# A change to a kernel

A Trainium2 kernel in Tile. Each change is traced through the code before it is run; then its result is given, and at the end why.

## The inputs

From the reference program:

~~~python
D_MODEL = 1024
BATCH = 1
SEQ = 512
DEPTH = 2
GRID_W = 64
CTX_LEN = 256
RWKV_WIDTH = D_MODEL // 2
HEAD_DIM = 64
RWKV_HEADS = RWKV_WIDTH // HEAD_DIM
LORA_W = 64
LORA_A = 64
LORA_G = 128
DECAY_SCALE = 0.606531
GN_EPS = 6.4e-4
RWKV_COLS = 3 * RWKV_WIDTH + 2 * LORA_W + 2 * LORA_A + LORA_G
RWKV_SPLITS = (RWKV_WIDTH, 2 * RWKV_WIDTH, 3 * RWKV_WIDTH, 3 * RWKV_WIDTH + LORA_W, 3 * RWKV_WIDTH + 2 * LORA_W,
               3 * RWKV_WIDTH + 2 * LORA_W + LORA_A, 3 * RWKV_WIDTH + 2 * LORA_W + 2 * LORA_A)
HYENA_WIDTH = D_MODEL // 2
HYENA_COLS = 3 * HYENA_WIDTH
FILTER_BANDS = 16
FILTER_EMB = 1 + 2 * FILTER_BANDS
FILTER_HIDDEN = 64
HYENA_MIN_DECAY = math.log(1e-2) / 1.5
HYENA_MAX_DECAY = math.log(1e-2) / 0.3
GATE_COLS = 2 * D_MODEL
PROJ_COLS = RWKV_COLS + HYENA_COLS + GATE_COLS
N_EXPERTS = 16
N_GROUPS = 4
EXPERTS_PER_GROUP = N_EXPERTS // N_GROUPS
TOP_K = 2
D_EXPERT = D_MODEL
MOE_BLOCK = 128
ALPHA = (2 * DEPTH) ** 0.25
LN_EPS = 1e-5
~~~

The reference program's inputs, by name, type and shape:

~~~text
x: float32 [1, 512, 1024]
c: float32 [1, 1024]
ctx: float32 [1, 256, 1024]
c_ctx: float32 [1024]
w_mod: float32 [2, 1024, 6144]
b_mod: float32 [2, 6144]
w_in: float32 [2, 1024, 5504]
rwkv_mu: float32 [2, 1920]
rwkv_w0: float32 [2, 2, 512]
rwkv_w2: float32 [2, 2, 64, 512]
rwkv_a0: float32 [2, 2, 512]
rwkv_a2: float32 [2, 2, 64, 512]
rwkv_g2: float32 [2, 128, 512]
rwkv_k_k: float32 [2, 512]
rwkv_k_a: float32 [2, 512]
rwkv_r_k: float32 [2, 512]
rwkv_lnx_g: float32 [2, 512]
rwkv_lnx_b: float32 [2, 512]
hy_conv_w: float32 [2, 3, 1536]
hy_conv_b: float32 [2, 1536]
hy_f_w1: float32 [2, 33, 64]
hy_f_b1: float32 [2, 64]
hy_f_w2: float32 [2, 64, 64]
hy_f_b2: float32 [2, 64]
hy_f_w3: float32 [2, 64, 64]
hy_f_b3: float32 [2, 64]
hy_f_wout: float32 [2, 64, 512]
hy_freq: float32 [2, 64]
hy_bias: float32 [2, 512]
w_branch: float32 [2, 2, 512, 1024]
w_out: float32 [2, 1024, 1024]
ln_g: float32 [2, 2, 1024]
ln_b: float32 [2, 2, 1024]
w_router: float32 [1024, 16]
router_bias: float32 [16]
w_gate: float32 [2, 16, 1024, 1024]
w_up: float32 [2, 16, 1024, 1024]
w_down: float32 [2, 16, 1024, 1024]
~~~

## The kernel

This version passes the check below. Parts that the changes do not touch are left out, as marked.

~~~python
import math
from contextlib import ExitStack
import numpy as np
import concourse.bass as bass
from concourse import mybir
F32 = mybir.dt.float32
F32R = mybir.dt.float32r
I32 = mybir.dt.int32
AF = mybir.ActivationFunctionType
ALU = mybir.AluOpType
AX = mybir.AxisListType
PSUM = bass.MemoryType.PSUM
DRAM = bass.MemoryType.DRAM
DS = 0.606531
ALPHA = 4.0 ** 0.25
LN_EPS = 1e-5
GN_EPS = 6.4e-4
NTOK, NCTX, NLAT = 768, 256, 512
RAW = 5, 10
AHEAD = 2, 2
CAPS = ([96] + [256] + [192] + [160] * 3 + [96] * 4 + [64] * 6, [96] + [192] + [128] + [96] * 5 + [64] * 8)
TURN = ([((0,),), ((2,), (11, 10)), ((1,), (13, 12)), ((3,), (6,)), ((4,), (7,)), ((5,), (8,)), ((9,),), ((15, 14),)],
        [((0,),), ((15, 14),), ((1,), (13, 12)), ((2,), (3,)), ((4,), (5,)), ((6,), (7,)), ((11, 10),), ((9, 8),)])
LATE = 1, 99
COMB = (2, 4)
XLO = (1, 3), ()
EARLY_V = ()
HH = [slice(0, 512), slice(512, 1024)]
SOME, YB, YW = 1, 1, (3, 2)
XG, XB = (3, 4), (2, 3)
FIN = (2, 3, 4, 5, 0, 1), (2, 3, 4, 5)
GMR = 6, 6
ACT_BUFS = 5, 4
GATES, NPI, NPM = (10, 6), (1, 1), (3, 3)
MODS = (0, 1, 2, 3), ()
RAWB, GSB = (3, 4), (2, 2)
def most_overflow(caps, slots, most):
    seen = {}
    def go(r, n, left):
        if r < 1:
            return 0
        key = (r, n, left)
        if key not in seen:
            best = 0
# ... lines 45 to 56 left out
NOVF = (most_overflow(CAPS[0], 2 * NTOK, NTOK), most_overflow(CAPS[1], 2 * NLAT, NLAT))
def rows_of(l):
    base, q, first = {}, 0, 0
    cut = max(0, len(TURN[l]) - LATE[l])
    for i, group in enumerate(TURN[l]):
        first = q if i == cut else first
        for ranks in group:
            for j, r in enumerate(ranks):
                base[r] = 128 * q + 64 * j
            q += -(-CAPS[l][ranks[0]] // 128)
    return [base[r] for r in range(16)], q, first
NSB = tuple(rows_of(l)[1] for l in range(2))
P_BMOD, P_MU, P_W0, P_A0, P_KK, P_KA, P_RK, P_CW, P_CB, P_HB, P_LG, P_LB, P_NG, P_NB = 0, 48, 63, 71, 79, 83, 87, 91, 127, 139, 143, 147, 151, 159
NPAR = 167
IO_BLK, IO_THR, IO_TOK, IO_UP, IO_CAP, IO_TRI = 192, 232, 240, 248, 376, 440
CON_COLS = (("ident", 128), ("maskR", 384), ("scan", 512), ("cols", 6), ("i16", 256), ("bones", 128), ("sel4", 2))
def perm_channels():
    out = []
    for jp in range(2):
        for hf in range(2):
            for m in range(2):
                h = 2 * (2 * jp + m) + (1 - hf)
                out += list(range(64 * h, 64 * h + 64))
    return np.array(out)
# ... lines 81 to 94 left out
def shape_constants():
    C = {}
# ... lines 97 to 112 left out
    C["sel4"] = np.tile(np.concatenate([np.eye(2), np.eye(2), np.zeros((28, 2))], 0), (4, 1))
# ... lines 114 to 147 left out
class Rwkv:
    def __init__(self, tc, nc, C, pools, emit_ctx=True):
        self.tc, self.nc, self.C = tc, nc, C
        self.pools = pools
        self.emit_ctx = emit_ctx
    RING = 2
    AHEAD = 1
    CD = 0
    def ring(self, pool, i):
        for d in range(2):
            self.PT[d, i] = pool.tile([128, 8, 65], F32, name=f"P{d}{i}", tag=f"P{d}{i}")
            self.TT[d, i] = pool.tile([128, 2, 4, 2, 192], F32, name=f"T{d}{i}", tag=f"T{d}{i}")
    def setup(self):
        pool = self.pools['st']
        for i in range(1, self.RING):
            self.ring(pool, i)
        self.W = pool.tile([128, 16, 32], F32, name="W", tag="W")
        self.Us = [pool.tile([128, 2, 2, 4, 192], F32, name=f"U{i}", tag=f"U{i}") for i in range(self.RING)]
        self.PB, self.SB = [[pool.tile([128, 4, 128], F32, name=f"{n}{d}", tag=f"{n}{d}") for d in range(2)] for n in ("PB", "SB")]
    def fill(self, d, i):
        nc, C = self.nc, self.C
        nc.gpsimd.memset(self.PT[d, i][:, :, 0 if d == 0 else 64], 1.0)
        t = self.TT[d, i]
        idn = lambda h: C['ident'][64*h:64*h+64, None, None, 64*h:64*h+64].to_broadcast([64, 2, 4, 64])
        nc.scalar.copy(t[0:64, :, :, 0, 0:64], idn(0))
        nc.scalar.copy(t[64:128, :, :, 1, 128:192], idn(1))
        if not self.emit_ctx:
            nc.gpsimd.memset(t[64:128, :, :, 0, 64:128], 0.0)
            nc.gpsimd.memset(t[0:64, :, :, 1, 64:128], 0.0)
    def zeros(self):
        ms = self.nc.gpsimd.memset
        for d in range(2):
            for t in (self.PB[d], self.SB[d]):
                ms(t[0:64, :, 64:128], 0.0)
                ms(t[64:128, :, 0:64], 0.0)
        ms(self.W[:, :, 16:32], 0.0)
        if not self.emit_ctx:
            for t in self.Us:
                ms(t[0:64, :, :, :, 64:128].rearrange("p d c j x -> p (d c j) x"), 0.0)
                ms(t[64:128, :, :, :, 0:64].rearrange("p d c j x -> p (d c j) x"), 0.0)
    def front(self, B, d, i):
# ... lines 189 to 194 left out
        rkk = w.tile([128, 3, 4, 128], F32, name="rkk", tag="rkk")
        nc.sync.dma_start(rkk, C['rkk'][pr])
        rT, kT, kkT = rkk[:, 0], rkk[:, 1], rkk[:, 2]
        tw = w.tile([128, 4, 128], F32, name="tw", tag="tw")
        ta = w.tile([128, 4, 128], F32, name="ta", tag="ta")
        for (dst, wt, src, b) in ((tw, C['w2'], C['lw'], C['w0h']), (ta, C['a2'], C['la'], C['a0h'])):
            ps = pl['psl'].tile([128, 4, 128], F32, name="psl", tag="psl")
# ... lines 202 to 212 left out
        P = self.PT[d, i % self.RING]
        o = 1 if d == 0 else 0
        nc.scalar.activation(P[:, :, o:o+64], cum, AF.Exp, scale=-DS/2)
        iP = w.tile([128, 4, 128], F32, name="iP", tag="iP")
# ... lines 217 to 219 left out
        def jct(ap):
            return ap.rearrange("p j (c t) -> p j c t", t=64)
        def od(ap):
            return ap if d == 0 else ap[:, :, :, ::-1]
        TT = self.TT[d, i % self.RING]
        T = [TT[:, c] for c in range(2)]
# ... lines 226 to 235 left out
        kkiP, kiP, g, an = w.tile([128, 4, 128], F32, name="kkiP", tag="kkiP"), iP, w.tile([128, 4, 128], F32, name="g", tag="g"), ta
# ... lines 237 to 241 left out
        lo, hi = slice(0, 64), slice(64, 128)
# ... lines 243 to 247 left out
    def back(self, B, d, i):
# ... lines 249 to 252 left out
        for c in range(2):
            for jp in range(2):
                pE = pl['psm'].tile([128, 2, 256], F32, name="pE", tag="psm")
                pO = pl['psm'].tile([128, 2, 256], F32, name="pO", tag="psm")
# ... lines 257 to 267 left out
                M = C['maskR'][:, d]
# ... lines 269 to 290 left out
    def inverse(self, B):
        nc, C, pl = self.nc, self.C, self.pools
        U = B['U']
# ... lines 294 to 297 left out
        def fv(flat, off, dims):
            return bass.AP(tensor=flat.tensor, offset=flat[:, off:].offset, ap=[list(flat.ap[0])] + [[s, n] for s, n in dims])
        flat = lambda t: t.rearrange("p a b -> p (a b)")
        D = ip.tile([128, 16, 16], F32, name="D", tag="D")
        for i in range(2):
            S = ip.tile([128, 16, 32], F32, name="S", tag="S", bufs=2)
# ... lines 304 to 312 left out
        X = ip.tile([128, 16, 16], F32, name="X", tag="X")
        Df, Xf = flat(D), flat(X)
        tt(Xf, Df, C['i16'], ALU.add)
        tmp = ip.tile([128, 512], F32, name="tmp", tag="tmp")
        Tv = ip.tile([128, 64], F32, name="Tv", tag="Tv")
# ... lines 318 to 337 left out
        XF = ip.tile([128, 16, 32], F32, name="XF", tag="S", bufs=2)
        for a in range(2):
            nc.scalar.activation(XF[:, :, 16 * a:16 * a + 16], X, AF.Copy, scale=cols[:, 4 + a:5 + a])
        Z = ip.tile([128, 16, 32], F32, name="Z", tag="Z")
        nc.vector.transpose(Z.rearrange("p h (a t) -> p t h a", a=2), XF)
        ZT = ip.tile([128, 16, 32], F32, name="ZT", tag="ZT")
        nc.vector.transpose(ZT, Z)
        W = self.W
        psm = pl['psi']
        half = lambda h: slice(64 * h, 64 * h + 64)
        def psi(n, name):
            t = [psm.tile([128, 16, n], F32, name=name, tag=f"psi{h}") for h in range(pl['npi'])]
            return [t[0], t[-1]]
# ... lines 351 to 366 left out
        ZT = ip.tile([128, 16, 32], F32, name="ZT", tag="ZT")
        nc.vector.transpose(ZT, Z)
        WT = ip.tile([128, 16, 32], F32, name="WT", tag="S", bufs=2)
# ... lines 370 to 387 left out
    def new(self, n):
        fp = n
        bp = (1 - n) if n < 2 else 5 - (n - 2)
        return dict(T={}, P={}, K2={}, pr=(fp, bp))
    def load_V(self, d, chunk, R):
        nc, C = self.nc, self.C
        V = C['Vr' if d else 'Vd'][chunk]
        nc.sync.dma_start(R[64:128, :, 0, :], V[64:128])
        nc.sync.dma_start(R[0:64, :, 1, :], V[0:64])
    def start(self):
        nc = self.nc
        self.R = {}
        for d, ch in ((0, 0), (1, 3)):
            R = self.pools['R'].tile([128, 4, 2, 64], F32, name=f"R{d}", tag=f"R{d}")
            nc.vector.memset(R[0:64, :, 0, :], 0.0)
            nc.vector.memset(R[64:128, :, 1, :], 0.0)
            self.load_V(d, ch, R)
            self.R[d] = R
        self.seen = set()
    def order(self, d):
        return list(range(12)) if d == 0 else [3, 2, 1, 0] + list(range(11, 3, -1))
    def chain(self, B, step, n):
        nc, C, pl = self.nc, self.C, self.pools
        for d in range(2):
# ... lines 412 to 416 left out
            R = self.R[d]; T = B['T'][d][c]; U = B['U'][:, d, c]; P = B['P'][d]
# ... lines 418 to 420 left out
            pA = pl['psC'].tile([128, 2, 4, 64], F32, name="pA", tag=f"cA{x}")
            pB = pl['psC'].tile([128, 4, 128], F32, name="pB", tag=f"cB{x}")
# ... lines 423 to 427 left out
            PB, SB = self.PB[d], self.SB[d]
# ... lines 429 to 449 left out
            if not last:
                Rn = pl['R'].tile([128, 4, 2, 64], F32, name=f"R{d}", tag=f"R{d}")
# ... lines 452 to 457 left out
            if emit:
                Y = C['Y'][:, chunk if self.emit_ctx else chunk - 4]
# ... lines 460 to 466 left out
    def early(self):
# ... lines 468 to 470 left out
        self.K2 = [pool.tile([128, 2, 4, 2, 2, 64], F32, name=f"K2{i}", tag=f"K2{i}") for i in range(2)]
# ... lines 472 to 479 left out
    def run(self):
        self.setup()
        B = self.B
# ... lines 483 to 500 left out
    def chain2(self, B, n):
        for step in range(2):
            self.chain(B, step, n)
def f32(ap):
    return ap.bitcast(F32)
class Kern:
    def __init__(self, tc, A, dbg=None):
        self.tc, self.nc, self.A = tc, tc.nc, A
        self.dbg = dbg or {}
        self.stop = self.dbg.get("stop")
    def hilo(self, hi, lo, src, engine=None):
        self.nc.scalar.copy(hi, src)
        (engine or self.nc.vector).tensor_tensor(lo, src, f32(hi), ALU.subtract)
    def mm3(self, out, lh, ll, rh, rl, first, last):
        mm = self.nc.tensor.matmul
        mm(out, lh, rh, start=first, stop=False)
        mm(out, lh, rl, start=False, stop=False)
        mm(out, ll, rh, start=False, stop=last)
    def dump(self, name, ap):
        if name in self.A:
            self.nc.sync.dma_start(self.A[name], ap)
    def run(self):
        with ExitStack() as st:
            self.g = st.enter_context(self.tc.tile_pool(name="glob", bufs=1))
            self.dr = st.enter_context(self.tc.tile_pool(name="dr", bufs=1, space=DRAM))
            self.x_st = st.enter_context(ExitStack())
            self.setup()
            for l in range(2):
                self.layer(l)
                if self.stop and self.stop[1] == l:
                    break
    def gt(self, shape, name, dtype=F32):
        return self.g.tile(shape, dtype, name=name, tag=name)
    def dt_(self, shape, name, dtype=F32):
        return self.dr.tile(shape, dtype, name=name, tag=name)
# ... lines 536 to 597 left out
    def zero_unused(self, pool):
        nc = self.nc
        zero = pool.tile([128, 512], F32, name="zero", tag="zero")
# ... lines 601 to 610 left out
    def mod(self, l, n, wr, sm, acc_, small, kk, dma, tag="mraw"):
        nc, C, A = self.nc, self.C, self.A
        acc = acc_()
        for k0 in range(0, 8, kk):
            raw = wr.tile([128, kk, 512], F32, name="mraw", tag=tag)
# ... lines 616 to 619 left out
        row = sm.tile([128, 512], F32, name="mrow", tag="mrow")
# ... lines 621 to 631 left out
        else:
            nc.tensor.matmul(p[0:2], C["sel4"], row, start=True, stop=True)
            b2 = sm.tile([2, 512], F32, name="mb", tag="mb")
# ... lines 635 to 639 left out
    def project(self, l, st):
# ... lines 641 to 643 left out
        pool = lambda name, bufs, **kw: st.enter_context(tc.tile_pool(name=name, bufs=bufs, **kw))
# ... lines 645 to 648 left out
        xin = s_in.enter_context(tc.tile_pool(name="xin", bufs=2))
        ps = pool("bps", 2, space=PSUM)
        s_pq = ExitStack()
        pq = s_pq.enter_context(tc.tile_pool(name="bpq", bufs=2, space=PSUM))
        if l == 0:
            mr, ms = (s_in.enter_context(tc.tile_pool(name=n, bufs=b)) for n, b in (("mraw", 4), ("msm", 1)))
        xh = xp.tile([128, 8, NTOK], F32R, name="xh", tag="xh")
        xl = xp.tile([128, 8, NTOK], F32R, name="xl", tag="xl")
        if l == 1:
            m = xin.tile([128, 16, 2], F32, name="m", tag="m", bufs=1)
# ... lines 659 to 666 left out
        for half in range(2):
            if l == 0:
                for i in range(2):
                    self.mod(0, half + 2 * i, mr, ms, lambda: pq.tile([128, 512], F32, name="hz", tag="hz"),
                             lambda: pq.tile([128, 512], F32, name="pq", tag="pq"), 4, (nc.sync, nc.scalar)[i])
                for tb in range(6 if half == 0 else 0):
                    xb[tb] = xin.tile([128, 1024], F32, name="xb", tag="xb", bufs=6)
                    (nc.sync, nc.scalar)[tb % 2].dma_start(xb[tb], self.xsrc(l, tb))
            for s, tbs in order[::-1] if l else order:
                n = 128 * len(tbs)
                c0 = 128 * tbs[0]
                for k in range(4 * half, 4 * half + 4):
                    p = ps.tile([128, 512], F32, name="pl", tag="pl")
                    for i, tb in enumerate(tbs):
                        nc.tensor.transpose(p[:, 128 * i:128 * i + 128], xb[tb][:, 128 * k:128 * k + 128], C["ident"])
                    t = xin.tile([128, 512], F32, name="xt", tag="xt")
# ... lines 683 to 685 left out
        self.mix = self.mix_st.enter_context(tc.tile_pool(name="mix", bufs=1, side="right"))
        self.lora = self.lora_st.enter_context(tc.tile_pool(name="lora", bufs=1, side="right"))
        self.lw = self.lora.tile([128, NTOK], F32, name="lw", tag="lw")
        self.la = self.lora.tile([128, NTOK], F32, name="la", tag="la")
        self.w2 = self.lora.tile([128, 512], F32, name="w2", tag="w2")
        self.a2 = self.lora.tile([128, 512], F32, name="a2", tag="a2")
# ... lines 692 to 698 left out
        sr = s_rkv.enter_context(tc.tile_pool(name="bsr", bufs=2, side="right"))
        s_hp = ExitStack()
        tabs = {}
        def tables():
            hp = s_hp.enter_context(tc.tile_pool(name="hy", bufs=1))
            for g in segl:
                for nm in (("dftl", "idftl"), ("dftc", "idftc"))[g["s"]]:
                    shp = list(A[nm].shape)
                    hi, lo = (hp.tile(shp, F32R, name=nm + q, tag=nm + q) for q in "hl")
                    hs = shp[2] * shp[1] // 2
                    f_ = lambda t: t.rearrange("p k f -> p (k f)")
                    for q in range(2):
                        S = slice(q * hs, q * hs + hs)
                        tr = sg.tile([128, NTOK], F32, name="kk", tag="kk")
# ... lines 713 to 721 left out
        def mod_pools(*bufs):
            mp["p"] = [s_mod.enter_context(tc.tile_pool(name=q, bufs=b)) for q, b in zip(("gmr", "gms"), bufs)]
        def mod():
            self.mod(*next(todo), *mp["p"], lambda: pq.tile([128, 512], F32, name="hz", tag="hz"),
                     lambda: pq.tile([128, 512], F32, name="pq", tag="pq"), 2, nc.sync)
# ... lines 727 to 730 left out
        def step():
            f = next(steps, None)
            if f:
                f()
        def block(b, ctx):
            raw = wr.tile([128, 8, 128], F32, name="raw", tag="raw")
            (nc.sync if b % 2 == 0 else nc.scalar).dma_start(raw, A["w_in"][l, b])
            hi = wh.tile([128, 8, 128], F32R, name="hi", tag="hi")
            lo = wh.tile([128, 8, 128], F32R, name="lo", tag="lo")
            self.hilo(hi, lo, raw)
            pl = ps.tile([128, 512], F32, name="pl", tag="pl")
            px = ps.tile([128, 256], F32, name="px", tag="px") if ctx else None
            L, X = slice(256, 768), slice(0, 256)
# ... lines 744 to 756 left out
        def shift(b, pl, px, dst):
# ... lines 758 to 764 left out
            for p0, p1 in zip(cuts, cuts[1:]):
                P = slice(p0, p1)
# ... lines 767 to 778 left out
        def conv(h, pl, px, dst):
            cw = lambda i: par[:, P_CW + 12 * i + h:P_CW + 12 * i + h + 1]
            cb = par[:, P_CB + h:P_CB + h + 1]
            for p, a, n in ((pl, 256, 512), (px, 0, 256)):
                if p is None:
                    continue
                nc.scalar.activation(dst[:, a:a + n], p, AF.Identity, scale=cw(1), bias=cb)
                stt(dst[:, a + 1:a + n], p[:, 0:n - 1], cw(0), dst[:, a + 1:a + n], ALU.mult, ALU.add)
                stt(dst[:, a:a + n - 1], p[:, 1:n], cw(2), dst[:, a:a + n - 1], ALU.mult, ALU.add)
        T = slice(0 if on else 256, 768)
        segs = ((256, 512), (0, 256)) if on else ((256, 512),)
        full = ((256, 512), (0, 256))
        st_tile = lambda name: sg.tile([128, NTOK], F32, name=name, tag=name)
        for b, dst, fn in ((12, self.lw, AF.Tanh), (13, self.la, None), (14, st_tile("v"), AF.Sigmoid)):
# ... lines 793 to 795 left out
            if fn is not None:
                S = slice(0 if cx else 256, 768)
# ... lines 798 to 800 left out
        for j in range(4):
# ... lines 802 to 810 left out
            for a, n in full:
                p = pq.tile([128, 512], F32, name="pq", tag="pq")
# ... lines 813 to 822 left out
            tf, tb = (sr.tile([128, NTOK], F32, name=q, tag=q) for q in ("tf", "tb"))
            for d, dst in ((0, tf), (1, tb)):
                for a, n in segs:
                    p = pq.tile([128, 512], F32, name="pq", tag="pq")
# ... lines 827 to 833 left out
            rb = sr.tile([128, 128], F32, name="rb", tag="rb")
            nc.vector.tensor_scalar(rb, C["bones"], par[:, P_RK + j:P_RK + j + 1], None, ALU.mult)
            for a, n in segs:
                p = pq.tile([128, 512], F32, name="pq", tag="pq")
# ... lines 838 to 843 left out
            for rev, dd in ((False, self.Vd), (True, self.Vr)):
                vt = sr.tile([128, NTOK], F32, name="vt", tag="vt", bufs=1)
                if rev:
                    vr = sr.tile([128, NTOK], F32, name="vr", tag="vr", bufs=1)
                    nc.scalar.copy(vr, v[:, ::-1])
                for a, n in full:
                    p = pq.tile([128, 512], F32, name="pq", tag="pq")
# ... lines 851 to 865 left out
        hq = s_hy.enter_context(tc.tile_pool(name="hyq", bufs=1))
        for j in range(4):
# ... lines 868 to 873 left out
            for g in segl:
# ... lines 875 to 878 left out
                F = hq.tile([128, 3, 384], F32, name="F", tag="F", bufs=2)
                nc.scalar.dma_start(F[:, :, :hw], self.Fd[l][s][j])
                zf = hq.tile([128, 2, 256], F32, name="zf", tag="zf")
# ... lines 882 to 884 left out
                zh = hq.tile([128, 4, 128], F32R, name="zh", tag="zh")
                zl = hq.tile([128, 4, 128], F32R, name="zl", tag="zl")
                p = pq.tile([128, 4, 128], F32, name="hz", tag="hz")
# ... lines 888 to 891 left out
                Z = []
                for e in range(2):
                    p = pq.tile([128, 512], F32, name="hz", tag="hz")
# ... lines 895 to 898 left out
                Y, t1 = (hq.tile([128, 2, 384], F32, name=q, tag=q, bufs=1) for q in ("Y", "t1"))
# ... lines 900 to 905 left out
                yh = hq.tile([128, 6, 128], F32R, name="yh", tag="yh", bufs=1)
                yl = hq.tile([128, 6, 128], F32R, name="yl", tag="yl", bufs=1)
                for e in range(2):
                    p = pq.tile([128, 4, 128], F32, name="hz", tag="hz")
# ... lines 910 to 912 left out
                p = pq.tile([128, 2, 256], F32, name="hz", tag="hz")
                if s == 0:
# ... lines 915 to 918 left out
                    od = hq.tile([128, 256], F32, name="od", tag="od", bufs=1)
# ... lines 920 to 934 left out
        if GATES[l] < 16:
            self.s_gx = ExitStack()
            gx = self.s_gx.enter_context(tc.tile_pool(name="gx", bufs=1, side="right"))
            self.gx = gx.tile([128, 8, 768 - T.start], F32, name="gx", tag="gx")
            self.gr = self.s_gx.enter_context(tc.tile_pool(name="gr", bufs=1, side="right"))
# ... lines 940 to 961 left out
    def xsrc(self, l, tb):
        if l == 0:
            return self.A["ctx"][128 * tb:128 * tb + 128] if tb < 2 else self.A["x"][128 * (tb - 2):128 * (tb - 2) + 128]
        return self.xd[tb]
    def rwkv_early(self, l):
        C, tc = self.C, self.tc
        st = self.rw_st = ExitStack()
        pool = lambda name, bufs, **kw: st.enter_context(tc.tile_pool(name=name, bufs=bufs, side="right", **kw))
        pools = dict(hi=pool("rhi", 1), w=pool("rw", 1), psm=pool("rpm", NPM[l], space=PSUM), psl=pool("rpl", 1, space=PSUM))
        dp = self.dpar[l]
        c = dict(rkk=self.rkk, Vd=self.Vd, Vr=self.Vr, lw=self.lw, la=self.la, w2=self.w2, a2=self.a2, w0h=dp[:, 15:23], a0h=dp[:, 23:31],
                 ka0=dp[:, 31:35], ka1=dp[:, 35:39], ident=C["ident"], maskR=C["maskR4"], scan=C["scan"], cols=C["cols"], i16=C["i16"])
        self.rw = Rwkv(tc, self.nc, c, pools, emit_ctx=self.ctx_on)
        self.rw.early()
    def rwkv(self, l, st):
# ... lines 977 to 980 left out
        pool = lambda name, bufs, s=st, **kw: s.enter_context(tc.tile_pool(name=name, bufs=bufs, **kw))
# ... lines 982 to 985 left out
        Y = self.Y = rw.C["Y"] = self.mix.tile([128, 12 - T0 // 64, 4, 64], F32, name="Y", tag="Y")
# ... lines 987 to 991 left out
        for j in range(GATES[l], 16):
            raw = []
            for h in range(2):
                raw.append(gr.tile([128, 4, 128], F32, name="raw", tag="raw", bufs=RAWB[l]))
                nc.sync.dma_start(raw[h], A["w_in"][l, 27 + j][:, 4 * h:4 * h + 4])
            for a, n in segs:
                p = gp.tile([128, 512], F32, name="gp", tag="gp")
                for k in range(8):
                    nc.tensor.matmul(p[:, :n], raw[k // 4][:, k % 4], self.gx[:, k, a - T0:a - T0 + n], start=k == 0, stop=k == 7)
                gs = gr.tile([128, 512], F32, name="gs", tag="gs", bufs=GSB[l])
# ... lines 1002 to 1012 left out
        self.m = yp.tile([128, 8, NTOK], F32, name="m", tag="m")
        s_gq = ExitStack()
        gq = pool("gq", 1, s_gq, side="right")
        gs, gb = (gq.tile([128, 4, NTOK], F32, name=q, tag=q) for q in ("gs", "gb"))
# ... lines 1017 to 1020 left out
        g2 = sg.tile([128, 4, 128], F32, name="g2", tag="wb")
# ... lines 1022 to 1028 left out
        def norm(sl, q):
            y = Y[:, slice(sl.start - T0 // 64, sl.stop - T0 // 64, sl.step)]
            sq = spare[:, 512 * q:512 * q + 512].rearrange("p (n j x) -> p n j x", n=2, j=4)
            mu, va = (sg.tile([128, 2, 4], F32, name=q, tag=q) for q in ("mu", "va"))
# ... lines 1033 to 1046 left out
        for b in range(4):
            for a, n in segs:
                p = self.pb.tile([128, 512], F32, name="pb", tag="pb")
                S = slice(a, a + n)
# ... lines 1051 to 1059 left out
        for jp in range(2):
            for cg in range(0 if on else 1, 3):
                p = ps.tile([128, 4, 128], F32, name="pt", tag="pt")
# ... lines 1063 to 1077 left out
    def operand(self, pool, k, name):
        return [pool.tile([128, k, NTOK], F32R, name=name + q, tag=name + q) for q in "hl"]
    def branch(self, l, i, sg):
# ... lines 1081 to 1084 left out
        for db in range(8):
            w = sg.tile([128, 4, 128], F32, name="wb", tag="wb")
            nc.sync.dma_start(w, A["w_branch"][l, db][:, i])
            hi, lo = (sg.tile([128, 4, 128], F32R, name=q, tag=q) for q in ("hi", "lo"))
            self.hilo(hi, lo, w)
            gt = sg.tile([128, NTOK], F32, name="gt", tag="gt")
            nc.sync.dma_start(gt[:, T0:], self.gd[8 * i + db][:, T0:])
            for a, n in ((256, 512), (0, 256)) if self.ctx_on else ((256, 512),):
                S = slice(a, a + n)
                p = self.pb.tile([128, 512], F32, name="pb", tag="pb")
# ... lines 1095 to 1104 left out
    def merge(self, l, st):
        nc, C, A, tc = self.nc, self.C, self.A, self.tc
        on = self.ctx_on
        pool = lambda s, name, bufs, **kw: s.enter_context(tc.tile_pool(name=name, bufs=bufs, **kw))
# ... lines 1109 to 1120 left out
        self.xp = self.x_st.enter_context(tc.tile_pool(name="xs", bufs=1, side="right"))
        self.xs = self.xp.tile([128, 6, 1024], F32, name="xs", tag="xs")
        if l == 0 and MODS[0]:
            self.mm_st = ExitStack()
            self.mm = [self.mm_st.enter_context(tc.tile_pool(name=q, bufs=b, side="right")) for q, b in (("mmr", 3), ("mms", 1))]
# ... lines 1126 to 1129 left out
        for s in ((0, 1) if on else (0,)):
            for ch in (2, 3, 4):
                rows[s, ch] = rp.tile([128, 1024], F32, name=f"row{s}{ch}", tag=f"row{s}{ch}")
                nc.scalar.dma_start(rows[s, ch], self.mrow(l, s, ch))
        lng, lnb = (rp.tile([128, 1024], F32, name=q, tag=q) for q in ("lng", "lnb"))
        nc.scalar.dma_start(lng, A["ln_g"][l, 0][None, :].to_broadcast([128, 1024]))
        nc.scalar.dma_start(lnb, A["ln_b"][l, 0][None, :].to_broadcast([128, 1024]))
        wrt = rp.tile([128, 8, 16], F32, name="wrt", tag="wrt")
# ... lines 1138 to 1143 left out
        for s in ((0, 1) if on else (0,)):
            t = sg.tile([128, 1024], F32, name="h_", tag="h_")
# ... lines 1146 to 1150 left out
        def load(h, q):
            w = wr.tile([128, 2, 512], F32, name="wo", tag="wo")
            nc.sync.dma_start(w, A["w_out"][l, 256 * q:256 * q + 256, 512 * h:512 * h + 512].rearrange("(k p) f -> p k f", p=128))
            oh = wh.tile([128, 2, 512], F32R, name="oh", tag="oh")
            ol = wh.tile([128, 2, 512], F32R, name="ol", tag="ol")
            self.hilo(oh, ol, w)
            return oh, ol
        def product(p, tb, q, w):
            K = slice(128 * tb, 128 * tb + 128)
            for i in range(2):
                k = 2 * q + i
                self.mm3(p, mh[:, k, K], ml[:, k, K], w[0][:, i], w[1][:, i], k == 0, k == 7)
        def evacuate(p, tb, h):
            H = slice(512 * h, 512 * h + 512)
            t = sg.tile([128, 512], F32, name="t", tag="t")
            tt(t, p, rows[1 if tb < 2 else 0, 2][:, H], ALU.mult)
            stt(self.xs[:, tb, H], self.xs[:, tb, H], ALPHA, t, ALU.mult, ALU.add)
        p = {tb: po.tile([128, 512], F32, name="po", tag="po") for tb in tbs}
# ... lines 1169 to 1177 left out
        for tb in tbs:
            p = po.tile([128, 512], F32, name="po", tag="po")
# ... lines 1180 to 1185 left out
            h_ = sg.tile([128, 1024], F32, name="h_", tag="h_")
# ... lines 1187 to 1190 left out
            nm = sg.tile([128, 1], F32, name="nm", tag="nm")
# ... lines 1192 to 1194 left out
            hT = sg.tile([128, 8, 128], F32, name="hT", tag="hT")
            for q in range(2):
                p = ps.tile([128, 4, 128], F32, name="ph", tag="ph")
# ... lines 1198 to 1201 left out
            p = ps.tile([128, 16], F32, name="plg", tag="plg")
# ... lines 1203 to 1209 left out
        if l == 0 and MODS[0]:
            for n in MODS[0]:
                self.mod(1, n, *self.mm, lambda: po.tile([128, 512], F32, name="po", tag="po"),
                         lambda: ps.tile([128, 512], F32, name="ph", tag="ph"), 4, nc.sync)
# ... lines 1214 to 1218 left out
    def mrow(self, l, s, ch):
        r = self.modrow[l][s, 1024 * ch:1024 * ch + 1024]
        return r[None, :].to_broadcast([128, 1024])
    def half(self, pool, src, tag="bs"):
        bs = pool.tile([128, 2, 6], F32, name="bs", tag=tag)
        self.nc.vector.bn_stats(bs[:, 0], src[:, 0:512])
        return bs
    def moments(self, sg, src, bs=None):
        nc = self.nc
        if bs is None:
            bs = self.half(sg, src)
        nc.vector.bn_stats(bs[:, 1], src[:, 512:1024])
        ag = sg.tile([128, 2], F32, name="ag", tag="ag")
        nc.vector.bn_aggr(ag, bs)
        rs = sg.tile([128, 2], F32, name="rs", tag="rs")
        nc.vector.tensor_scalar(rs[:, 0:1], ag[:, 1:2], LN_EPS, None, ALU.add)
        nc.vector.reciprocal(rs[:, 0:1], rs[:, 0:1])
        nc.scalar.activation(rs[:, 0:1], rs[:, 0:1], AF.Sqrt)
        return ag[:, 0:1], rs[:, 0:1]
    def normalise(self, sg, dst, src, bs=None):
        mu, rs = self.moments(sg, src, bs)
        nm = sg.tile([128, 1], F32, name="nm", tag="nm")
        self.nc.vector.tensor_scalar(nm, mu, rs, -1.0, ALU.mult, ALU.mult)
        self.nc.scalar.activation(dst, src, AF.Identity, bias=nm, scale=rs)
    def filter_steps(self, l, ps):
        return [f for s in range(2 if l == 0 else 1) for f in self.filter_steps1(l, s, ps)]
    def filter_steps1(self, l, s, ps):
# ... lines 1246 to 1253 left out
        pool = lambda st, name, bufs: v[st].enter_context(tc.tile_pool(name=name, bufs=bufs))
        bank = lambda: ps.tile([128, 512], F32, name="hz", tag="hz")
        def start():
            one = pool("st", "f1", 1)
            v["fh"], v["fl"] = (one.tile([128, nb, 512], F32R, name=q, tag=q) for q in ("fh", "fl"))
            v["rn"] = one.tile([128, 4], F32, name="rn", tag="rn")
            v["F"] = pool("st", "fF", 2)
            f2 = v["f2"] = pool("s2", "f2", 1)
            v["h"] = f2.tile([33, n], F32, name="ze", tag="ze")
            nc.sync.dma_start(v["h"], A["zemb"][:, ho:ho + n])
            fw = v["fw"] = f2.tile([64, 3, 64], F32, name="fw", tag="fw")
# ... lines 1265 to 1267 left out
            v["fo"] = f2.tile([64, 512], F32, name="fo", tag="fo")
            nc.sync.dma_start(v["fo"], A["hy_f_wout"][l])
            v["fb"] = f2.tile([64, 4], F32, name="fb", tag="fb")
            nc.sync.dma_start(v["fb"], A["fvec"][l])
            v["ones"] = f2.tile([128, 2], F32, name="ones", tag="ones")
            nc.vector.memset(v["ones"], 1.0)
        def mlp(i):
# ... lines 1275 to 1277 left out
            K = 33 if i == 0 else 64
            h = f2.tile([64, n], F32, name=f"hn{i}", tag="hn", bufs=2)
            q = f2.tile([64, n], F32, name="q", tag="q")
# ... lines 1281 to 1290 left out
        def taps():
            f2 = v["f2"]
            pn = ps.tile([128, 512], F32, name="pq", tag="pq")[:, 0:8 * nb].rearrange("p (c b o) -> p c b o", c=4, o=2)
            for b in range(nb):
                dec = f2.tile([128, 512], F32, name="dec", tag="dec", bufs=2)
# ... lines 1296 to 1306 left out
        def part(q):
# ... lines 1308 to 1310 left out
            tr, th, tl = (v["w"].tile([128, nb, hw], d, name=x, tag=x) for x, d in (("tr", F32), ("th", F32R), ("tl", F32R)))
            nc.scalar.dma_start(tr, A[tab][:, :, q * hw:q * hw + hw])
            self.hilo(th, tl, tr)
            for c in range(4):
                p = bank()[:, :hw]
                K = slice(128 * c, 128 * c + 128)
                for b in range(nb):
                    self.mm3(p, fh[:, b, K], fl[:, b, K], th[:, b], tl[:, b], b == 0, b == nb - 1)
                F = v["F"].tile([128, hw], F32, name="F", tag="F")
# ... lines 1320 to 1332 left out
    def route_setup(self):
        nc, A = self.nc, self.A
        R = self.rt = lambda shape, name, dt=F32: self.xp.tile(shape, dt, name=name, tag=name)
# ... lines 1336 to 1345 left out
    def route(self, pool, t0, t1):
# ... lines 1347 to 1350 left out
        def Q(n, name):
            return pool.tile([128, 4 * n], F32, name=name, tag=name)[:, 0:nb * n]
# ... lines 1353 to 1365 left out
        def ranks(v, n):
            v = v.rearrange("p (g e) -> p g e", e=4)
            E4 = [128, nb * n // 4, 4, 4]
            gt, eq = (Q(4 * n, f"{q}{n}").rearrange("p (g j i) -> p g j i", j=4, i=4) for q in ("gt", "eq"))
            a, b = bc(v[:, :, None, :], E4), bc(v[:, :, :, None], E4)
            tt(gt, a, b, ALU.is_gt)
            tt(eq, a, b, ALU.is_equal)
            tt(eq, eq, bc(io[:, None, IO_TRI:IO_TRI + 16].rearrange("p g (j i) -> p g j i", j=4), E4), ALU.mult)
            tt(gt, gt, eq, ALU.add)
            rk = Q(n, f"rk{n}")
            red(rk.rearrange("p (g j) -> p g j", j=4), gt, AX.X, ALU.add)
            return rk
# ... lines 1378 to 1399 left out
    def moe(self, l, st):
        nc, C, A, tc = self.nc, self.C, self.A, self.tc
        on = self.ctx_on
        pool = lambda s, name, bufs, **kw: s.enter_context(tc.tile_pool(name=name, bufs=bufs, **kw))
# ... lines 1404 to 1409 left out
        NB = nsb + novf
# ... lines 1411 to 1413 left out
        self.P = dict(wr=wr)
        if l == 0:
            self.P["wh"] = pool(s_eh, "ehl", 4)
        self.raws = [self.weights(l, self.P, 0, (0, 2, 1, 3, 4, 5)[q // 2], q % 2) for q in range(RAW[l])]
        R = lambda shape, name, dt=F32: rt.tile(shape, dt, name=name, tag=name)
        io, wts = self.io, self.wts
        base, _, first = rows_of(l)
# ... lines 1421 to 1432 left out
        for s in ((0, 1) if on else (0,)):
            grow[s] = R([128, 1024], f"g{s}")
            nc.scalar.dma_start(grow[s], self.mrow(l, s, 5))
        def pools(s2):
            return dict(self.P, x=pool(s2, "ex", 2), a=pool(s2, "ea", 2), pg=pool(s2, "epg", 2, space=PSUM))
        def unit(rows, q, shared):
            return (rows, *((idx[0:rows, q:q + 1], own[0:rows, :, q]) if q else (idx0[0:rows], own0[0:rows])),
                    None if q >= first else self.yd[128 * q:128 * q + rows], shared)
        units = {ranks: [unit(min(128, (len(ranks) * caps[ranks[0]]) - 128 * i), base[ranks[0]] // 128 + i, len(ranks) > 1) for i in range(-(-caps[ranks[0]] // 128))]
                 for group in TURN[l] for ranks in group}
        P = pools(s_eh)
        room = [[f32(P["x"].tile([128, 8, 2, 128], F32R, name=q, tag=q + "256")).rearrange("p a b c -> p (a b c)"), 0] for q in ("xa" if l == 0 else "")]
        room += [[P["x"].tile([128, 8, 128], F32, name=q, tag=q + "128", bufs=XB[l]).rearrange("p a b -> p (a b)"), 0] for q in ("xa" if l == 0 else "xxaa")]
        room += [[P["x"].tile([128, 1024], F32, name="xg", tag="xg", bufs=XG[l]), 0] for _ in range(0 if l == 0 else 2)]
        def Q(shape, name):
            n = math.prod(shape[1:])
            t = next(t for t in room if t[1] + n <= t[0].shape[1])
            t[1] += n
            v = t[0][:, t[1] - n:t[1]]
            return v.rearrange("p (" + " ".join("abcd"[:len(shape) - 1]) + ") -> p " + " ".join("abcd"[:len(shape) - 1]), **dict(zip("abcd", shape[1:])))
        bank = lambda: P["pg"].tile([128, 512], F32, name="acc", tag="acc", bufs=6)
# ... lines 1454 to 1462 left out
        mm = nc.tensor.matmul
        pi = bank()[:, 0:2 * NB].rearrange("p (c q) -> p c q", c=2)
        for a, e in ((0, nb - 2), (nb - 2, nb)):
            K = slice(a, e)
# ... lines 1467 to 1488 left out
        self.after, self.blocks = None, []
# ... lines 1490 to 1494 left out
        key = Q([128, 16], "key")
# ... lines 1496 to 1587 left out
        def early(P):
            ys = {}
            def fetch(tb):
                if tb % 3:
                    y = f32(P["x"].tile([128, 8, 2, 128], F32R, name="x", tag="x256")).rearrange("p a b c -> p (a b c)")
                    y = [y[:, 0:1024], y[:, 1024:2048]]
                else:
                    y = [P["x"].tile([128, 1024], F32, name="xg", tag="xg", bufs=XG[l]) for i in range(2)]
                for i in range(2):
                    nc.gpsimd.indirect_dma_start(out=y[i], out_offset=None, in_=self.yd, in_offset=bass.IndirectOffsetOnAxis(ap=slot[:, i, tb:tb + 1], axis=0))
                ys[tb] = y
# ... lines 1599 to 1610 left out
        def overflow(P, after):
            n_over = nc.values_load(nov[0:1, 0:1], min_val=0, max_val=novf)
            with tc.For_i(0, n_over, 1) as i:
                ev = nc.sync.value_load(oex[0:1, bass.ds(i, 1)], min_val=0, max_val=15)
                ci = P["x"].tile([128, 1], I32, name="ci", tag="ci")
                co = P["x"].tile([128, 3], F32, name="co", tag="co")
# ... lines 1617 to 1626 left out
        def halves():
            for tb in FIN[l]:
                nc.vector.bn_stats(hs[tb][:, 0], self.xs[:, tb, 0:512])
        def finish(sg):
            for tb in FIN[l]:
                x = self.xs[:, tb]
                if l == 0:
                    self.normalise(sg, x, x, hs[tb])
                    if tb > 1:
                        b = sg.tile([128, 1024], F32, name="b", tag="b")
# ... lines 1637 to 1640 left out
                b = sg.tile([128, 1024], F32, name="b", tag="b")
# ... lines 1642 to 1676 left out
        with ExitStack() as s2:
            sg = pool(s2, "cst", 4 if l else 2, side="right")
            if l == 0 and MODS[1]:
                mps = pool(s2, "mps", 2, space=PSUM)
                for n in MODS[1]:
                    self.mod(1, n, wr, sg, *(lambda q=q: mps.tile([128, 512], F32, name=q, tag=q) for q in ("ma", "mb")), 4, nc.sync, "raw")
# ... lines 1683 to 1685 left out
    def gather(self, l, P, units):
        xs = []
        for rows, idx, *_ in units:
            xg = P["x"].tile([128, 1024], F32, name="xg", tag="xg", bufs=XG[l])
            self.nc.gpsimd.indirect_dma_start(out=xg[0:rows], out_offset=None, in_=self.hd, in_offset=bass.IndirectOffsetOnAxis(ap=idx, axis=0))
            xs.append(xg)
        return xs
    def splits(self, l, rows, n):
        return l == 0 and n == 1 and rows == 128
    def operands(self, l, P, units, xgs):
        out = []
        for (rows, *_), xg in zip(units, xgs):
            split = self.splits(l, rows, 2 if units[0][4] else 1)
            t = self.operand_tile(P, rows, "x", split)
            for q in range(2):
                p = P["pg"].tile([128, 4, rows], F32, name="pt", tag="pt")
# ... lines 1702 to 1704 left out
                K = slice(4 * q, 4 * q + 4)
# ... lines 1706 to 1711 left out
    def operand_tile(self, P, rows, name, split):
        if split:
            return P["x"].tile([128, 8, 2, rows], F32R, name=name, tag=name + "256")
        return P["x"].tile([128, 8, 128], F32, name=name, tag=name + "128", bufs=XB[self.l])[:, :, 0:rows]
    def expert(self, l, P, evs, units, xs):
# ... lines 1717 to 1720 left out
        for u, (rows, *_) in enumerate(units):
# ... lines 1722 to 1724 left out
            elif rows == 128:
                pieces.append((u, 128, 0, 0, split))
            else:
                pieces += [(u, 64, 0, 0, False)] * (rows >= 64) + [(u, 32, rows // 64 * 64, 0, False)] * (rows % 64 > 0)
        mine = [[p for p in pieces if p[3] == j] for j in range(n)]
        hilo = any(p[4] for p in pieces)
        bank = lambda: P["pg"].tile([128, 512], F32, name="acc", tag="acc", bufs=6)
        mm = nc.tensor.matmul
        def chunk(c, j, ops, after):
            acc = [bank() for p in mine[j]]
            for s2 in range(2):
                raw = self.raws.pop(0) if self.raws else self.weights(l, P, evs[j], c, s2)
                for s in range(2):
                    if hilo:
                        hi, lo = self.weight_parts(P, raw, s)
                    for (u, w, o, _, split), a in zip(mine[j], acc):
                        op, G = ops[u], 128 // w
                        if split:
                            for i in range(2):
                                k = 4 * s2 + 2 * s + i
                                self.mm3(a, op[:, k, 0], op[:, k, 1], hi[:, i], lo[:, i], k == 0, k == 7)
                            continue
                        for i in (range(2 * s, 2 * s + 2) if w > 32 else range(4 * s)):
                            k = 4 * s2 + i
                            x = op[:, k, o:o + w]
                            if c < 4:
                                for g in range(G):
                                    mm(a[w * g:w * g + w, 0:4 * w], x, raw[:, i, 4 * w * g:4 * w * g + 4 * w], start=k == 0, stop=k == 7)
                            else:
                                g = k % G
                                mm(a[w * g:w * g + w], x, raw[:, i], start=k < G, stop=k >= 8 - G)
                    self.some()
                if s2 == 0:
                    self.flush()
            self.after = lambda: after(acc)
        act, ops, out, g, sel = {}, {}, {}, {}, {}
        def hidden(j, f):
            def done(acc):
                for (u, w, o, *_), a in zip(mine[j], acc):
                    f(act[u][:, 4 * o:4 * o + 4 * w], a[:, 0:4 * w])
            return done
        def gate(j):
            def done(acc):
                if j == 0:
                    for u in range(len(units)):
                        act[u] = P["a"].tile([128, 512], F32, name="act", tag="act", bufs=ACT_BUFS[l])
                hidden(j, lambda t, a: nc.scalar.activation(t, a, AF.Silu))(acc)
            return done
        def up(h, j):
            def done(acc):
                hidden(j, lambda t, a: tt(t, a, t, ALU.mult))(acc)
                if h == 0 and j == 0:
                    for u, (rows, *_) in enumerate(units):
                        ops[u] = self.operand_tile(P, rows, "a", any(p[4] for p in pieces if p[0] == u))
                for u, w, o, _, split in mine[j]:
                    turned(h, ops[u], act[u][:, 4 * o:4 * o + 4 * w], w, o, split)
            return done
        def turned(h, t, src, w, o, split):
            m, G = w // 32, 128 // w
            p = P["pg"].tile([128, m, 128], F32, name="pt", tag="pt")
            for i in range(m):
                nc.tensor.transpose(p[:, i], src[:, 128 * i:128 * i + 128], self.C["ident"])
            K = slice(4 * h, 4 * h + 4)
            if split:
                self.hilo(t[:, K, 0], t[:, K, 1], p)
            else:
                nc.scalar.copy(t[:, K, o:o + w].rearrange("p (g i) r -> p g i r", g=G), p.rearrange("p i (g r) -> p g i r", g=G))
        def total(a, w, o, scale):
            t = P["a"].tile([128, 512], F32, name="sum", tag="y", bufs=3)[o:o + 64]
            if w == 64:
                nc.scalar.activation(t, a[64 - o:128 - o], AF.Copy, scale=scale)
                return a[o:o + 64], t
            nc.scalar.copy(t, a[64 - o:128 - o])
            tt(t, a[o:o + 64], t, ALU.add)
            v = P["a"].tile([128, 512], F32, name="sum", tag="y", bufs=3)[o:o + 32]
            nc.scalar.activation(v, t[32:64], AF.Copy, scale=scale)
            return t[0:32], v
        def add(u, h):
            rows, _, own, *_ = units[u]
            b0 = 0 if self.ctx_on else 2
            if h == 0:
                if l:
                    sel[u] = P["x"].tile([128, 512], F32R, name="sel", tag="sel", bufs=3)
                else:
                    sel[u] = P["wh"].tile([128, 2, 512], F32R, name="hi", tag="hi").rearrange("p a b -> p (a b)")
# ... lines 1810 to 1812 left out
            if l:
                hi, lo = (P["a"].tile([128, 512], F32R, name=q, tag=q, bufs=YB)[0:rows] for q in ("yh", "yl"))
            else:
                hi, lo = (P["wh"].tile([128, 2, 512], F32R, name=q, tag=q)[0:rows, 0] for q in ("hi", "lo"))
            self.hilo(hi, lo, out[u][0:rows])
            def block(tb):
                p = P["pg"].tile([128, 512], F32, name="pt", tag="pt")
                s = sel[u][0:rows, 128 * (tb - b0):128 * (tb - b0) + 128]
                mm(p, s, hi, start=True, stop=False)
                mm(p, s, lo, start=False, stop=True)
                x = self.xs[:, tb, 512 * h:512 * h + 512]
                tt(x, p, x, ALU.add)
            self.blocks += [lambda tb=tb: block(tb) for tb in range(b0, 6)]
        def down(h, j):
            H = slice(512 * h, 512 * h + 512)
            def done(acc):
                for u, (rows, _, own, dst, _) in enumerate(units):
                    if j == 0:
                        out[u] = P["a"].tile([128, 512], F32, name="y", tag="yw", bufs=YW[l])
                        if dst is None and l == 0:
                            g[u] = P["a"].tile([128, 512], F32, name="g", tag="act", bufs=ACT_BUFS[l])
# ... lines 1834 to 1836 left out
                for (u, w, o, *_), a in zip(mine[j], acc):
                    rows, _, own, dst, _ = units[u]
                    R = slice(o, o + w)
# ... lines 1840 to 1870 left out
    def weights(self, l, P, e, c, half):
        raw = P["wr"].tile([128, 4, 512], F32, name="raw", tag="raw")
        e = slice(e, e + 1) if isinstance(e, int) else bass.ds(e, 1)
        self.nc.sync.dma_start(raw, self.A["w_exp"][l, e, c, :, 4 * half:4 * half + 4].rearrange("o p k f -> p (o k) f"))
        return raw
    def weight_parts(self, P, raw, s):
        hi, lo = (P["wh"].tile([128, 2, 512], F32R, name=q, tag=q) for q in ("hi", "lo"))
        self.hilo(hi, lo, raw[:, 2 * s:2 * s + 2])
        return hi, lo
    def flush(self):
        f, self.after = self.after, None
        if f:
            f()
    def some(self, n=SOME):
        for f in self.blocks[:n]:
            f()
        del self.blocks[:n]
_NAMES = ["x", "ctx", "cc", "par", "w_mod", "b_mod", "w_in", "w2", "a2", "g2", "w_branch", "w_out", "ln_g", "ln_b", "w_router", "router_bias",
          "w_exp", "hy_f_w1", "hy_f_w2", "hy_f_w3", "hy_f_wout", "fvec"]
def layout(inputs):
    I = {k: np.asarray(v) for k, v in inputs.items()}
    a = np.ascontiguousarray
    D = {}
# ... lines 1894 to 1924 left out
def kernel(**inputs):
# ... lines 1926 to 1930 left out
    for k, v in {**layout(inputs), **shape_constants()}.items():
        arrays["in_" + k] = v
        A[k] = nc.dram_tensor("in_" + k, v.shape, mybir.dt.from_np(v.dtype), kind="ExternalInput").ap()
    A["out"] = nc.dram_tensor("out_0", (NLAT, 1024), F32, kind="ExternalOutput").ap()
# ... lines 1935 to 1939 left out
~~~

## The check

Each version is built for the chip and then run in the instruction-level simulator with its race detector on. The run must end, and the outputs must be finite and agree with the reference within bounds. A version can fail by a data race, a semaphore race, a deadlock, NaN or inf, wrong values, a read of memory that it has not written, or a refusal by the build. The simulator fills memory that was never written with NaN and refuses most reads of bytes that still belong to an earlier tile. Tile gives a tile its slot at its first write; tiles of one tag take their slots in the order in which the code first writes them, while other ready work may be reordered; a deadlock over slots is found when the kernel is built. The race detector takes semaphore waits and drains, with what follows from them, as order. Queue order serves between TensorE's matmuls and transposes, except in the row-tile case below; on another engine it does not order a compute instruction's write after an earlier compute instruction's read, whatever the distance. It also counts as data races, when nothing orders them, two engines on one PSUM bank and 32-partition quadrant, reads included; two matmuls from different row tiles of one tiling mode into one bank and quadrant; and two Pool instructions in which different Q7 cores both read or both write the same 16 partitions, the cores being counted from each operand's start partition. A wait on an engine's compute instruction covers its earlier compute instructions. Most reads of SBUF or PSUM bytes last written under another tensor's name are refused, padding included.

## Change 1, to the kernel above

~~~diff
--- before.py
+++ after.py
@@ -26,7 +26,7 @@
 XLO = (1, 3), ()
 EARLY_V = ()
 HH = [slice(0, 512), slice(512, 1024)]
-SOME, YB, YW = 1, 1, (3, 2)
+SOME, YB, YW = 4, 1, (3, 2)
 XG, XB = (3, 4), (2, 3)
 FIN = (2, 3, 4, 5, 0, 1), (2, 3, 4, 5)
 GMR = 6, 6
@@ -1732,30 +1732,30 @@
         mm = nc.tensor.matmul
         def chunk(c, j, ops, after):
             acc = [bank() for p in mine[j]]
+            raws = []
             for s2 in range(2):
-                raw = self.raws.pop(0) if self.raws else self.weights(l, P, evs[j], c, s2)
+                raws.append(self.raws.pop(0) if self.raws else self.weights(l, P, evs[j], c, s2))
                 for s in range(2):
                     if hilo:
-                        hi, lo = self.weight_parts(P, raw, s)
+                        hi, lo = self.weight_parts(P, raws[s2], s)
                     for (u, w, o, _, split), a in zip(mine[j], acc):
-                        op, G = ops[u], 128 // w
                         if split:
                             for i in range(2):
                                 k = 4 * s2 + 2 * s + i
-                                self.mm3(a, op[:, k, 0], op[:, k, 1], hi[:, i], lo[:, i], k == 0, k == 7)
-                            continue
-                        for i in (range(2 * s, 2 * s + 2) if w > 32 else range(4 * s)):
-                            k = 4 * s2 + i
-                            x = op[:, k, o:o + w]
-                            if c < 4:
-                                for g in range(G):
-                                    mm(a[w * g:w * g + w, 0:4 * w], x, raw[:, i, 4 * w * g:4 * w * g + 4 * w], start=k == 0, stop=k == 7)
-                            else:
-                                g = k % G
-                                mm(a[w * g:w * g + w], x, raw[:, i], start=k < G, stop=k >= 8 - G)
-                    self.some()
-                if s2 == 0:
+                                self.mm3(a, ops[u][:, k, 0], ops[u][:, k, 1], hi[:, i], lo[:, i], k == 0, k == 7)
+            for q, ((u, w, o, _, split), a) in enumerate(sorted(zip(mine[j], acc), key=lambda p: -p[0][1])):
+                if not split:
+                    for k in range(8):
+                        x, raw = ops[u][:, k, o:o + w], raws[k // 4][:, k % 4]
+                        if c < 4:
+                            for g in range(128 // w):
+                                mm(a[w * g:w * g + w, 0:4 * w], x, raw[:, 4 * w * g:4 * w * g + 4 * w], start=k == 0, stop=k == 7)
+                        else:
+                            g, G = k % (128 // w), 128 // w
+                            mm(a[w * g:w * g + w], x, raw, start=k < G, stop=k >= 8 - G)
+                if q == 0:
                     self.flush()
+            self.some()
             self.after = lambda: after(acc)
         act, ops, out, g, sel = {}, {}, {}, {}, {}
         def hidden(j, f):
~~~

### Trace

1. The diff by hunk.
   - Hunk 1: `SOME` goes from 1 to 4. It is the default `n` of `some()`, so it sets how many deferred `block(tb)` closures run per call. It touches PSUM tag `pt`, `self.xs`, and the `yh`/`yl`/`sel` tiles or the `wh` slots.
   - Hunk 2a: `raws` now holds both weight halves of a chunk (pool `wr`, tag `raw`).
   - Hunk 2b: the `s2`/`s` loop keeps only weight splitting and the split-piece `mm3`.
   - Hunk 2c: unsplit pieces go into a new loop, piece by piece in descending `w`, with all eight `k` for each.
   - Hunk 2d: `flush()` moves from the end of `s2 == 0` to after the first piece of the new loop. `some()` is called once per chunk.

2. `SOME`. The old chunk called `some(1)` four times; the new one calls `some(4)` once, so the rate is still four blocks per chunk. In layer 1 `b0 = 2`, so one `add` appends four blocks, and with the move they run at the end of the chunk whose flush appended them. In layer 0 `b0 = 0` gives six: four run at that chunk's end and two at the next.

3. Can `yh` with `YB = 1` deadlock? For two layer 1 units (cap 192 gives rows 128 and 64), `yh` of unit 1 waits for unit 0's four blocks, which come later in the code. Those blocks read unit 0's `sel`, `hi`, `lo` and add into `xs` through `pt`; none of them needs unit 1's `yh`. The printed lines show no cycle; how `done` calls `add` is left out.

4. `raws`. Per chunk two tiles of `[128, 4, 512]` fp32 are live. Prefetch order is `(0, 2, 1, 3, 4, 5)[q // 2], q % 2`, so pops still give half 0 then half 1 of the same `c`. With `RAW[0] = 5` the third chunk pops one and loads half 1 on demand, as before. The bufs of `wr` are left out, but five prefetched tiles coexist, so two fit. That closes.

5. Index check for the new matmuls. `raws[k // 4][:, k % 4]` is `[128, 512]`; at k = 0, 5, 7 it is half 0 column 0, half 1 column 1, half 1 column 3, which matches `k = 4 * s2 + i`. For `c < 4`, w = 64: g = 0, 1 write partitions 0–63 and 64–127, columns 0–255, from `raw[:, 256 * g:256 * g + 256]`. For `c >= 4`, w = 32: k = 0..3 start in quadrants 0..3 and k = 4..7 stop there.

6. Do groups clear each other's accumulation? Each piece has its own `bank()`, a full 2 KiB. Within it the g groups occupy different 32-partition quadrants, and the Trainium skill's PSUM page states that the clear by a first matmul covers the bank on the written quadrants only. Contraction always uses 128 partitions, so no row tiles differ. `sorted` makes a new list, so `after(acc)` still pairs `mine[j]` with `acc`. This closes.

7. Can `flush()` be skipped? It runs at `q == 0`, also when that piece is split, since the test stands outside `if not split`. It needs `mine[j]` non-empty; the printed unsplit lines add a piece for any `rows` with `rows >= 64` or a remainder. That closes for the printed cases.

8. What does the flush write, and does the current chunk read it? `up(h, j)` allocates `ops[u]` at `h == 0` and calls `turned(h, ...)`. That writes `K = slice(4 * h, 4 * h + 4)`: h = 0 fills k = 0..3, h = 1 fills k = 4..7. These `done` functions are stored in `self.after` and run in the following chunk's flush.

9. The chunk sequence is 0, 2, 1, 3, 4, 5 by the prefetch order. The down products are `c >= 4`, whose matmuls contract the turned operand over k = 0..7. With n = 1 and the expert alone in its turn, chunk 3's `after` is up half 1, and it runs during chunk 4. In the old text, chunk 4 issued only k = 0..3 in `s2 == 0` (for w = 32, `range(4 * s)` gives the four at s = 1), then flushed, which wrote k = 4..7, and then issued k = 4..7. The position of the old flush supplied exactly this write.

10. The new chunk 4, first trip. Layer 0, `TURN[0][0] = ((0,),)`, cap 96: one unit, rows 96, not shared and not split. Pieces are w = 64 at o = 0 and w = 32 at o = 64. After sorting, q = 0 is w = 64. Its loop runs `for k in range(8)`: k = 0..3 read `ops[0][:, 0:4, 0:64]`, written by `turned(0)`. At k = 4 it reads `ops[0][:, 4, 0:64]`, and k = 5..7 follow. Only afterwards does `if q == 0: self.flush()` run `turned(1)`, whose `nc.scalar.copy` writes `t[:, 4:8, 0:64]`.

11. Can scheduling rescue it? Tile derives dependencies from the order in which instructions are traced. The matmul at k = 4 has no earlier write of those bytes in this tile, so the later copy becomes a write after read and waits for the matmul. The wrong order is thus enforced on every schedule. `expert`'s own calling lines are partly left out; an extra flush there before chunk 4 is not shown, and the old split at `s2 == 0` fits the mid-chunk flush.

12. What do those bytes hold? `ops[0]` is `operand_tile(P, 96, "a", False)`: tag `a128`, `XB[0] = 2` slots of `[128, 8, 128]` fp32. It is a new tile at its first write; the k = 4..7 part has no writer under it. The space may have served earlier pools. So the bytes are either never written or left by another tile. The w = 32 piece at q = 1 comes after the flush and reads valid data.

13. Other cases. Split pieces take `ops[u][:, k, 0]` for k = 4..7 in the first loop, also before any flush, so a 128-row layer 0 unit whose expert runs alone has the same gap. For n = 2, if j runs inside c, up half 1 of j = 0 is flushed in chunk (3, 1), and the gap may be absent; that loop is left out. Chunks 0 to 3 read `xs` operands prepared outside the flush, and chunk 5 comes after it.

14. Weighing. Slots, indices and PSUM groups hold. The gap at chunk 4 is met in the first single-rank expert, on every schedule: k = 4..7 of the down operand are read before `turned(1)` writes them. The forecast is a refused read of unwritten or foreign bytes; NaN in the accumulator is the nearest alternative, if the slot happens to be fresh and only its values are noticed.

Verdict before the run: it reads memory that it has not written, or goes out of bounds (chance of passing: 3 in 100).

### Result

The version read memory that it had not written, or went out of bounds.

~~~text
RuntimeError: Attempt to read data for sbuf tensor a_10419 (id: 885) accessed memory that's potentially conflicting with
  - row03_9241 (line 1132, 
~~~

## Trying a fix

Steps 9, 10, 12 and 13 found it. `a_10419` (id 885) is the `operand_tile` named `"a"`; `row03_9241`, from line 1132, is the `merge` row s = 0, ch = 3, whose bytes still lie under k = 4..7. The message is cut after that owner.

~~~diff
--- before.py
+++ after.py
@@ -1744,7 +1744,11 @@
                                 k = 4 * s2 + 2 * s + i
                                 self.mm3(a, ops[u][:, k, 0], ops[u][:, k, 1], hi[:, i], lo[:, i], k == 0, k == 7)
-            for q, ((u, w, o, _, split), a) in enumerate(sorted(zip(mine[j], acc), key=lambda p: -p[0][1])):
+                if s2 == 0 and hilo:
+                    self.flush()
+            for (u, w, o, _, split), a in sorted(zip(mine[j], acc), key=lambda p: -p[0][1]):
                 if not split:
                     for k in range(8):
+                        if k == 4:
+                            self.flush()
                         x, raw = ops[u][:, k, o:o + w], raws[k // 4][:, k % 4]
                         if c < 4:
@@ -1754,6 +1758,4 @@
                             g, G = k % (128 // w), 128 // w
                             mm(a[w * g:w * g + w], x, raw, start=k < G, stop=k >= 8 - G)
-                if q == 0:
-                    self.flush()
             self.some()
             self.after = lambda: after(acc)
~~~

Split and unsplit pieces now both read k = 4..7 only after `turned(1)` is traced. A second `flush()` finds `self.after` empty and does nothing. Banks stay within the six of `acc` and two of `pt`, with at most two pieces per chunk in the printed caps. The remaining risk is a slot cycle or value fault around the four delayed blocks, where `sel`, `hi` and `lo` live until the chunk's end; it looks small. Chance of passing: 86 in 100.

The patched version passed the check.

In the patched code chunk 4 reads k = 4..7 after the flush, and the pass bears out that this order was what was missing; the patched version was not run on a chip. The forecast's remark that `sel`, `hi` and `lo` live until the chunk's end is too short for layer 0: one `add` queues six blocks there and `some()` runs four per chunk, so they are still needed in the next chunk. The patch cures the fault for split and unsplit pieces, though no run tested either flush alone. It gives up the change's flush after the whole first piece in every chunk, though the printed lines show the need only in chunk 4; a `c == 4` condition could keep the later flush elsewhere.

## Why change 1 failed

The deciding rule comes from the code and the message: a read has to be traced after the write that supplies its bytes, because a write traced later is ordered behind the read. Before the change, the flush under `if s2 == 0` stood between k = 0..3 and k = 4..7 and gave that order.

On a chip (not run), leftover bytes would be multiplied by chunk 4's weights for k = 4..7 and give wrong sums.

The trace in hindsight. Steps 8 to 10 hold and decided it. The result settles step 12's open alternative: the bytes had belonged to another tile and were not fresh memory. Step 13's split case is the same fault, and the patched version gives it its own flush at `s2 == 0`. Step 2's statement that the layer 1 blocks run at the end of the chunk that queued them holds for one unit only: if two units are added in one flush, as step 3 takes it, eight blocks are queued and four of them wait for a later chunk. Step 3 rested on the left-out caller of `add`, and step 4 on an unprinted buffer count, argued from the five prefetched tiles. Step 13's remark on two experts depended on a left-out loop. The lines that give `up(1, j)` to chunk 3 in step 9 are left out as well; the prefetch order supports that reading, and the passing run agrees with it.

To carry over. When a change regroups a loop around a deferred callback such as `flush()`, list what the callback writes and check that each read that needs those bytes is still traced after it.
